# Expert up-projection reworked: paired hi/lo moving operand in one full-bank matmul, halves summed on GpSimd, GELU deferred by one tile

A Trainium2 kernel in raw Bass, reviewed for correctness before it was run.

## The reference

~~~python
import jax, jax.numpy as jnp
from jax import lax
import numpy as np
import math
D_MODEL = 1024
BATCH = 1
SEQ = 256
DEPTH = 2
CHUNK = 64
EPS = 1e-6
HEAD_DIM = 64
ATTN_WIDTH = D_MODEL // 2
ATTN_HEADS = ATTN_WIDTH // HEAD_DIM
ROPE_DIM = HEAD_DIM // 4
ROPE_THETA = 500000.0
IDX_HEADS = 4
IDX_DIM = 64
IDX_SCALE = (IDX_DIM ** -0.5) * (IDX_HEADS ** -0.5)
TOPK_MAX = 256
QBLOCK = 64
CONV_WIDTH = D_MODEL // 2
CONV_GROUPS = 8
CONV_K = 3
N_BRANCH = 2
MLP_HIDDEN = 4 * D_MODEL
PROJ_SIZES = (ATTN_WIDTH, ATTN_WIDTH, ATTN_WIDTH, IDX_HEADS * IDX_DIM, IDX_DIM, IDX_HEADS,
              CONV_WIDTH, CONV_WIDTH, CONV_WIDTH, N_BRANCH * D_MODEL)
IN_COLS = sum(PROJ_SIZES)
def rmsnorm(x, g):
    xf = x.astype(jnp.float32)
    y = xf * lax.rsqrt(jnp.mean(xf * xf, axis=-1, keepdims=True) + EPS)
    return (y * g.astype(jnp.float32)).astype(x.dtype)
def rope_tables(T):
    inv = 1.0 / (ROPE_THETA ** (jnp.arange(0, ROPE_DIM, 2, dtype=jnp.float32) / ROPE_DIM))
    ang = jnp.arange(T, dtype=jnp.float32)[:, None] * inv[None, :]
    return jnp.cos(ang), jnp.sin(ang)
def apply_partial_rope(x, cos, sin):
    half = ROPE_DIM // 2
    xr = x[..., :ROPE_DIM].astype(jnp.float32)
    x1, x2 = xr[..., :half], xr[..., half:]
    c = cos[None, :, None, :]
    s = sin[None, :, None, :]
    rot = jnp.concatenate([x1 * c - x2 * s, x2 * c + x1 * s], axis=-1)
    return jnp.concatenate([rot.astype(x.dtype), x[..., ROPE_DIM:]], axis=-1)
def dsa_attention(q, k, v, iq, ik, iw):
    B, T, H, Dh = q.shape
    topk = min(TOPK_MAX, T // 4)
    nblk = T // QBLOCK
    key_pos = jnp.arange(T)
    scale = Dh ** -0.5
    ikf = ik.astype(jnp.float32)
    def block(i):
        t0 = i * QBLOCK
        qb = lax.dynamic_slice_in_dim(q, t0, QBLOCK, axis=1)
        iqb = lax.dynamic_slice_in_dim(iq, t0, QBLOCK, axis=1).astype(jnp.float32)
        iwb = lax.dynamic_slice_in_dim(iw, t0, QBLOCK, axis=1).astype(jnp.float32)
        tpos = t0 + jnp.arange(QBLOCK)
        limit = (tpos // CHUNK + 1) * CHUNK
        admissible = key_pos[None, :] < limit[:, None]
        logits = jnp.einsum('bthd,bsd->bths', iqb, ikf)
        score = jnp.einsum('bths,bth->bts', jax.nn.relu(logits), iwb) * IDX_SCALE
        score = jnp.where(admissible[None], score, -jnp.inf)
        _, idx = lax.top_k(score, topk)
        valid = idx < limit[None, :, None]
        kg = jax.vmap(lambda kk, ii: kk[ii])(k, idx)
        vg = jax.vmap(lambda vv, ii: vv[ii])(v, idx)
        s = jnp.einsum('bthd,btkhd->bthk', qb, kg).astype(jnp.float32) * scale
        s = jnp.where(valid[:, :, None, :], s, -jnp.inf)
        p = jax.nn.softmax(s, axis=-1).astype(v.dtype)
        return jnp.einsum('bthk,btkhd->bthd', p, vg)
    out = lax.map(block, jnp.arange(nblk))
    return out.transpose(1, 0, 2, 3, 4).reshape(B, T, H * Dh)
def short_conv(xc, conv_w):
    T = xc.shape[1]
    xp = jnp.pad(xc, ((0, 0), (CONV_K - 1, 0), (0, 0)))
    out = xp[:, 0:T] * conv_w[0]
    for j in range(1, CONV_K):
        out = out + xp[:, j:j + T] * conv_w[j]
    return out
def first_inputs(seed: int = 0) -> dict:
    key = jax.random.key(seed)
    ks = jax.random.split(key, 12)
    f32 = jnp.float32
    x = jax.random.normal(ks[0], (BATCH, SEQ, D_MODEL), f32)
    norm_mix = 1.0 + 0.02 * jax.random.normal(ks[1], (DEPTH, D_MODEL), f32)
    w_in = jax.random.normal(ks[2], (DEPTH, D_MODEL, IN_COLS), f32) * D_MODEL ** -0.5
    conv_w = jax.random.normal(ks[3], (DEPTH, CONV_K, CONV_WIDTH), f32) * CONV_K ** -0.5
    w_attn_out = jax.random.normal(ks[4], (DEPTH, ATTN_WIDTH, D_MODEL), f32) * ATTN_WIDTH ** -0.5
    w_conv_out = jax.random.normal(ks[5], (DEPTH, CONV_WIDTH, D_MODEL), f32) * CONV_WIDTH ** -0.5
    w_mix_out = jax.random.normal(ks[6], (DEPTH, D_MODEL, D_MODEL), f32) * D_MODEL ** -0.5
    norm_mlp = 1.0 + 0.02 * jax.random.normal(ks[7], (DEPTH, D_MODEL), f32)
    w_mlp_up = jax.random.normal(ks[8], (DEPTH, D_MODEL, MLP_HIDDEN), f32) * D_MODEL ** -0.5
    w_mlp_down = jax.random.normal(ks[9], (DEPTH, MLP_HIDDEN, D_MODEL), f32) * MLP_HIDDEN ** -0.5
    norm_final = 1.0 + 0.02 * jax.random.normal(ks[10], (D_MODEL,), f32)
    return {"x": x, "norm_mix": norm_mix, "w_in": w_in, "conv_w": conv_w,
            "w_attn_out": w_attn_out, "w_conv_out": w_conv_out, "w_mix_out": w_mix_out,
            "norm_mlp": norm_mlp, "w_mlp_up": w_mlp_up, "w_mlp_down": w_mlp_down,
            "norm_final": norm_final}
def first_block(x, norm_mix, w_in, conv_w, w_attn_out, w_conv_out, w_mix_out,
              norm_mlp, w_mlp_up, w_mlp_down, norm_final):
    B, T, D = x.shape
    cos, sin = rope_tables(T)
    offsets = np.cumsum(PROJ_SIZES)[:-1].tolist()
    for l in range(DEPTH):
        u = rmsnorm(x, norm_mix[l])
        proj = u @ w_in[l]
        q, k, v, iq, ik, iw, cB, cC, ch, g = jnp.split(proj, offsets, axis=-1)
        q = apply_partial_rope(q.reshape(B, T, ATTN_HEADS, HEAD_DIM), cos, sin)
        k = apply_partial_rope(k.reshape(B, T, ATTN_HEADS, HEAD_DIM), cos, sin)
        v = v.reshape(B, T, ATTN_HEADS, HEAD_DIM)
        iq = apply_partial_rope(iq.reshape(B, T, IDX_HEADS, IDX_DIM), cos, sin)
        ik = apply_partial_rope(ik[:, :, None, :], cos, sin)[:, :, 0, :]
        y_attn = dsa_attention(q, k, v, iq, ik, iw) @ w_attn_out[l]
        y_conv = (cB * short_conv(cC * ch, conv_w[l])) @ w_conv_out[l]
        gates = jax.nn.sigmoid(g.reshape(B, T, N_BRANCH, D))
        merged = gates[:, :, 0] * y_attn + gates[:, :, 1] * y_conv
        x = x + merged @ w_mix_out[l]
        u = rmsnorm(x, norm_mlp[l])
        x = x + jnp.square(jax.nn.relu(u @ w_mlp_up[l])) @ w_mlp_down[l]
    return rmsnorm(x, norm_final)
DEPTH_2 = 1
N_HEADS_A = 8
N_KV_A = 2
GROUP_A = N_HEADS_A // N_KV_A
N_HEADS_B = 8
WINDOW = 128
WIN_BLOCK = 128
T5_BUCKETS = 32
T5_MAX_DIST = 128
GRID_W = 64
NA_ROWS = 8
NA_COLS = 16
PEER_HEADS = 8
PEER_KEYS = 128
N_EXPERTS = PEER_KEYS * PEER_KEYS
PEER_QDIM = 256
PEER_HALF = PEER_QDIM // 2
PEER_TOPK = 16
PEER_CHUNK = 128
NEG = -1e30
W_QA = N_HEADS_A * HEAD_DIM
W_KVA = N_KV_A * HEAD_DIM
W_B = N_HEADS_B * HEAD_DIM
D_MIX = W_QA + W_B
D_IN = W_QA + 2 * W_KVA + 3 * W_B
IN_SPLITS = [W_QA, W_QA + W_KVA, W_QA + 2 * W_KVA, W_QA + 2 * W_KVA + W_B, W_QA + 2 * W_KVA + 2 * W_B]
def rms_norm(x, g):
    xf = x.astype(jnp.float32)
    y = xf * lax.rsqrt(jnp.mean(xf * xf, axis=-1, keepdims=True) + EPS)
    return (y * g.astype(jnp.float32)).astype(x.dtype)
def modulate(h, shift, scale):
    return h * (1.0 + scale[:, None, :]) + shift[:, None, :]
def t5_bucket(rel):
    half = T5_BUCKETS // 2
    max_exact = half // 2
    ret = jnp.where(rel > 0, half, 0)
    n = jnp.abs(rel)
    nf = jnp.maximum(n, 1).astype(jnp.float32)
    large = max_exact + (jnp.log(nf / max_exact) / math.log(T5_MAX_DIST / max_exact)
                         * (half - max_exact)).astype(jnp.int32)
    large = jnp.minimum(large, half - 1)
    return ret + jnp.where(n < max_exact, n, large)
def windowed_gqa(q, k, v, sink, t5_table):
    B, S = q.shape[0], q.shape[1]
    nb = S // WIN_BLOCK
    span = WIN_BLOCK + 2 * WINDOW
    pad = ((0, 0), (WINDOW, WINDOW), (0, 0), (0, 0))
    k_pad = jnp.pad(k, pad)
    v_pad = jnp.pad(v, pad)
    i = jnp.arange(WIN_BLOCK)[:, None]
    j = jnp.arange(span)[None, :]
    rel = j - WINDOW - i
    band = jnp.abs(rel) <= WINDOW
    bias = t5_table[t5_bucket(rel)].transpose(2, 0, 1).astype(jnp.float32)
    scale = HEAD_DIM ** -0.5
    sink_f = sink.astype(jnp.float32)
    def block(b):
        qb = lax.dynamic_slice_in_dim(q, b * WIN_BLOCK, WIN_BLOCK, axis=1)
        qb = qb.reshape(B, WIN_BLOCK, N_KV_A, GROUP_A, HEAD_DIM)
        kb = lax.dynamic_slice_in_dim(k_pad, b * WIN_BLOCK, span, axis=1)
        vb = lax.dynamic_slice_in_dim(v_pad, b * WIN_BLOCK, span, axis=1)
        s = jnp.einsum('bqgrd,bkgd->bgrqk', qb, kb).astype(jnp.float32)
        s = s.reshape(B, N_HEADS_A, WIN_BLOCK, span) * scale + bias
        kpos = b * WIN_BLOCK - WINDOW + jnp.arange(span)
        valid = band & ((kpos >= 0) & (kpos < S))[None, :]
        s = jnp.where(valid, s, NEG)
        sink_col = jnp.broadcast_to(sink_f[None, :, None, None], (B, N_HEADS_A, WIN_BLOCK, 1))
        p = jax.nn.softmax(jnp.concatenate([s, sink_col], axis=-1), axis=-1)[..., :span]
        p = p.astype(v.dtype).reshape(B, N_KV_A, GROUP_A, WIN_BLOCK, span)
        o = jnp.einsum('bgrqk,bkgd->bqgrd', p, vb)
        return o.reshape(B, WIN_BLOCK, N_HEADS_A * HEAD_DIM)
    out = lax.map(block, jnp.arange(nb))
    return out.transpose(1, 0, 2, 3).reshape(B, S, N_HEADS_A * HEAD_DIM)
def neighbourhood_attention(q, k, v, rpb):
    B, S = q.shape[0], q.shape[1]
    rows = S // GRID_W
    kr = min(NA_ROWS, rows)
    q_g = q.reshape(B, rows, GRID_W, N_HEADS_B, HEAD_DIM)
    k_g = k.reshape(B, rows, GRID_W, N_HEADS_B, HEAD_DIM)
    v_g = v.reshape(B, rows, GRID_W, N_HEADS_B, HEAD_DIM)
    cols = jnp.arange(GRID_W)
    col_start = jnp.clip(cols - NA_COLS // 2, 0, GRID_W - NA_COLS)
    col_idx = col_start[:, None] + jnp.arange(NA_COLS)[None, :]
    col_off = col_idx - cols[:, None] + (NA_COLS - 1)
    scale = HEAD_DIM ** -0.5
    rpb_f = rpb.astype(jnp.float32)
    def row_block(r):
        rs = jnp.clip(r - kr // 2, 0, rows - kr)
        q_r = lax.dynamic_index_in_dim(q_g, r, axis=1, keepdims=False)
        k_band = lax.dynamic_slice_in_dim(k_g, rs, kr, axis=1)
        v_band = lax.dynamic_slice_in_dim(v_g, rs, kr, axis=1)
        k_win = k_band[:, :, col_idx]
        v_win = v_band[:, :, col_idx]
        s = jnp.einsum('bchd,bkcwhd->bhckw', q_r, k_win).astype(jnp.float32) * scale
        row_off = rs + jnp.arange(kr) - r + (NA_ROWS - 1)
        bias = rpb_f[:, row_off[None, :, None], col_off[:, None, :]]
        s = (s + bias[None]).reshape(B, N_HEADS_B, GRID_W, kr * NA_COLS)
        p = jax.nn.softmax(s, axis=-1).reshape(B, N_HEADS_B, GRID_W, kr, NA_COLS).astype(v.dtype)
        return jnp.einsum('bhckw,bkcwhd->bchd', p, v_win)
    out = lax.map(row_block, jnp.arange(rows))
    return out.transpose(1, 0, 2, 3, 4).reshape(B, S, N_HEADS_B * HEAD_DIM)
def peer(h, w_query, sub_keys, u_experts, v_experts):
    B, S, D = h.shape
    tokens = h.reshape(B * S // PEER_CHUNK, PEER_CHUNK, D)
    def chunk(xc):
        qh = (xc @ w_query).reshape(PEER_CHUNK, PEER_HEADS, PEER_QDIM)
        s1 = jnp.einsum('thd,hnd->thn', qh[..., :PEER_HALF], sub_keys[:, 0]).astype(jnp.float32)
        s2 = jnp.einsum('thd,hnd->thn', qh[..., PEER_HALF:], sub_keys[:, 1]).astype(jnp.float32)
        v1, i1 = lax.top_k(s1, PEER_TOPK)
        v2, i2 = lax.top_k(s2, PEER_TOPK)
        cand = (v1[..., :, None] + v2[..., None, :]).reshape(PEER_CHUNK, PEER_HEADS, PEER_TOPK * PEER_TOPK)
        vs, ci = lax.top_k(cand, PEER_TOPK)
        e1 = jnp.take_along_axis(i1, ci // PEER_TOPK, axis=-1)
        e2 = jnp.take_along_axis(i2, ci % PEER_TOPK, axis=-1)
        idx = e1 * PEER_KEYS + e2
        g = jax.nn.softmax(vs, axis=-1)
        u_sel = u_experts[idx]
        v_sel = v_experts[idx]
        z = jnp.einsum('td,thkd->thk', xc, u_sel)
        a = (jax.nn.gelu(z.astype(jnp.float32)) * g).astype(xc.dtype)
        return jnp.einsum('thk,thkd->td', a, v_sel)
    out = lax.map(chunk, tokens)
    return out.reshape(B, S, D)
def second_inputs(seed: int = 0) -> dict:
    key = jax.random.key(seed)
    ks = jax.random.split(key, 20)
    f32 = jnp.float32
    D = D_MODEL
    nrm = lambda k, shape, s: jax.random.normal(k, shape, f32) * s
    return {
        "x": nrm(ks[0], (BATCH, SEQ, D), 1.0),
        "c": nrm(ks[1], (BATCH, D), 1.0),
        "w_ada": nrm(ks[2], (DEPTH_2, D, 6 * D), 0.5 * D ** -0.5),
        "b_ada": nrm(ks[3], (DEPTH_2, 6 * D), 0.02),
        "norm1_g": 1.0 + nrm(ks[4], (DEPTH_2, D), 0.02),
        "w_in": nrm(ks[5], (DEPTH_2, D, D_IN), D ** -0.5),
        "sink_a": nrm(ks[6], (DEPTH_2, N_HEADS_A), 0.5),
        "t5_table": nrm(ks[7], (T5_BUCKETS, N_HEADS_A), 0.3),
        "rpb_b": nrm(ks[8], (DEPTH_2, N_HEADS_B, 2 * NA_ROWS - 1, 2 * NA_COLS - 1), 0.3),
        "out_norm_a": 1.0 + nrm(ks[9], (DEPTH_2, W_QA), 0.02),
        "out_norm_b": 1.0 + nrm(ks[10], (DEPTH_2, W_B), 0.02),
        "w_out": nrm(ks[11], (DEPTH_2, D_MIX, D), D_MIX ** -0.5),
        "norm2_g": 1.0 + nrm(ks[12], (DEPTH_2, D), 0.02),
        "w_query": nrm(ks[13], (DEPTH_2, D, PEER_HEADS * PEER_QDIM), D ** -0.5),
        "sub_keys": nrm(ks[14], (DEPTH_2, PEER_HEADS, 2, PEER_KEYS, PEER_HALF), PEER_HALF ** -0.5),
        "u_experts": nrm(ks[15], (DEPTH_2, N_EXPERTS, D), D ** -0.5),
        "v_experts": nrm(ks[16], (DEPTH_2, N_EXPERTS, D), 1.0),
        "final_g": 1.0 + nrm(ks[17], (D,), 0.02),
    }
def second_block(x, c, w_ada, b_ada, norm1_g, w_in, sink_a, t5_table, rpb_b, out_norm_a, out_norm_b,
              w_out, norm2_g, w_query, sub_keys, u_experts, v_experts, final_g):
    B, S, D = x.shape
    c_act = jax.nn.silu(c)
    for layer in range(DEPTH_2):
        ada = c_act @ w_ada[layer] + b_ada[layer]
        shift1, scale1, gate1, shift2, scale2, gate2 = jnp.split(ada, 6, axis=-1)
        h = modulate(rms_norm(x, norm1_g[layer]), shift1, scale1)
        proj = h @ w_in[layer]
        qa, ka, va, qb, kb, vb = jnp.split(proj, IN_SPLITS, axis=-1)
        o_a = windowed_gqa(qa.reshape(B, S, N_HEADS_A, HEAD_DIM),
                           ka.reshape(B, S, N_KV_A, HEAD_DIM),
                           va.reshape(B, S, N_KV_A, HEAD_DIM),
                           sink_a[layer], t5_table)
        o_b = neighbourhood_attention(qb.reshape(B, S, N_HEADS_B, HEAD_DIM),
                                      kb.reshape(B, S, N_HEADS_B, HEAD_DIM),
                                      vb.reshape(B, S, N_HEADS_B, HEAD_DIM),
                                      rpb_b[layer])
        mixed = jnp.concatenate([rms_norm(o_a, out_norm_a[layer]),
                                 rms_norm(o_b, out_norm_b[layer])], axis=-1)
        x = x + gate1[:, None, :] * (mixed @ w_out[layer])
        h2 = modulate(rms_norm(x, norm2_g[layer]), shift2, scale2)
        x = x + gate2[:, None, :] * peer(h2, w_query[layer], sub_keys[layer],
                                          u_experts[layer], v_experts[layer])
    return rms_norm(x, final_g)
def setup_inputs(seed=0):
    out = dict(first_inputs(seed))
    for name, value in second_inputs(seed + 1).items():
        if name != "x":
            out[name + "_2"] = value
    return out
def reference(
    x, norm_mix, w_in, conv_w, w_attn_out, w_conv_out, w_mix_out, norm_mlp, w_mlp_up,
    w_mlp_down, norm_final, c_2, w_ada_2, b_ada_2, norm1_g_2, w_in_2, sink_a_2, t5_table_2,
    rpb_b_2, out_norm_a_2, out_norm_b_2, w_out_2, norm2_g_2, w_query_2, sub_keys_2, u_experts_2,
    v_experts_2, final_g_2,
):
    x = first_block(
        x, norm_mix, w_in, conv_w, w_attn_out, w_conv_out, w_mix_out, norm_mlp, w_mlp_up,
        w_mlp_down, norm_final,
    )
    return second_block(
        x, c_2, w_ada_2, b_ada_2, norm1_g_2, w_in_2, sink_a_2, t5_table_2, rpb_b_2,
        out_norm_a_2, out_norm_b_2, w_out_2, norm2_g_2, w_query_2, sub_keys_2, u_experts_2,
        v_experts_2, final_g_2,
    )
_drawn_inputs = setup_inputs
def setup_inputs(seed=0):
    import zlib
    import numpy as np
    out = dict(_drawn_inputs(seed))
    spreads = {}
    factors = {'norm1_g_2': 4.387,
     'sink_a_2': 64.0,
     'out_norm_a_2': 58.667,
     'out_norm_b_2': 51.328,
     'final_g_2': 23.235,
     'norm2_g_2': 13.419}
    for name, (base, spread) in spreads.items():
        noise = np.random.default_rng([zlib.crc32(name.encode()), seed]).standard_normal(out[name].shape)
        drawn = base * np.exp(spread * noise) if base else spread * noise
        out[name] = __import__('jax').numpy.asarray(drawn.astype(out[name].dtype))
    for name, factor in factors.items():
        out[name] = (out[name] * factor).astype(out[name].dtype)
    return out
~~~

## The kernel before

This version passed the check below.

Parts that the change does not touch are left out, as marked.

~~~python
import numpy as np
from contextlib import ExitStack
import concourse.bass as bass
from concourse import mybir
F32 = mybir.dt.float32
F32R = mybir.dt.float32r
U32 = mybir.dt.uint32
ALU = mybir.AluOpType
ACT = mybir.ActivationFunctionType
AX = mybir.AxisListType
ENG = mybir.EngineType
P = 128
T, D = 256, 1024
NT, KD = T // P, D // P
LAYERS = 2
H, DH = 8, 64
W = H * DH
KW = W // P
IH = 4
TOPK = T // 4
CHUNK = 64
TAPS = 3
HID = 4 * D
KH = HID // P
ROPE, ROPE_THETA = DH // 4, 500000.0
EPS = 1e-6
WINDOW, T5_BUCKETS, T5_MAX = 128, 32, 128
GRID_W, NA_ROWS, NA_COLS = 64, 8, 16
ROWS = T // GRID_W
PH, PK, PT = 8, 128, 16
BIAS_W = T + P
T5_W = BIAS_W + P
NA_DR = 2 * ROWS - 1
ROOT_GUESS = float(0x5F3759DF)
BIG = 1e30
OUT_OF_BLOCK = -3.0e38
TAKEN = -3.4e38
PIECE = 1024
RING = 4
AHEAD = 3
N_LAYER = 60 + 2 * KH
ADA_GROUPS = 6
ADA_RING = 4
ADA_PER_LAYER = ADA_GROUPS // LAYERS
N_MIXER2 = 18 + KD
N_QUERY = 2 * PH
N_PIECES = LAYERS * N_LAYER + N_MIXER2 + N_QUERY + 2 * PK
SEL_PIECES = 8
FIRST = PH * SEL_PIECES + RING
assert N_LAYER % RING == 0 and KH - 4 == ADA_PER_LAYER * KD + 4 and KD % ADA_RING == 0
class Line:
    def __init__(self, eng, sem):
        self.eng, self.sem, self.n, self.seen = eng, sem, 0, {}
    def wait(self, *marks):
        for mark in marks:
            if mark is None:
                continue
            sem, value = mark
# ... lines 59 to 67 left out
    def go(self, marks, method, *args, **kw):
        self.wait(*marks)
        return self.done(method(*args, **kw))
    def restart(self):
        self.n, self.seen = 0, {}
def build(nc, stream, x_in, gains1, gains2, gain_cols, conv_w, w_ada, b_ada, c_cols, kept_in, rope_in, na_mask_in,
          t5_in, t5_hot, rpb_pad, sinks, sub_keys, gain_out, out):
    ctx = ExitStack()
    with ctx:
        def sb(c, name, shape, dt=F32):
            return c.enter_context(nc.sbuf_tensor(name, shape, dt))
        def sem(name):
            return ctx.enter_context(nc.semaphore(name))
        t5_dram = nc.dram_tensor("t5_by_distance", [1, H * T5_W], F32, kind="Internal").ap()
        t5_rows = nc.dram_tensor("t5_rows", [P, H * T5_W], F32, kind="Internal").ap()
        rpb_rows = nc.dram_tensor("rpb_rows", [GRID_W, H * NA_DR * P], F32, kind="Internal").ap()
        x_dram = nc.dram_tensor("x_parked", [NT, P, D], F32, kind="Internal").ap()
        ada_dram = nc.dram_tensor("ada_rows", [ADA_GROUPS, D], F32, kind="Internal").ap()
        raw = sb(ctx, "raw", [P, RING, PIECE])
        w_hi = sb(ctx, "w_hi", [P, RING, PIECE], F32R)
        w_lo = sb(ctx, "w_lo", [P, RING, PIECE], F32R)
        u_hi = sb(ctx, "u_hi", [P, KD, T], F32R)
        u_lo = sb(ctx, "u_lo", [P, KD, T], F32R)
        a_hi = sb(ctx, "a_hi", [P, 2, T], F32R)
        a_lo = sb(ctx, "a_lo", [P, 2, T], F32R)
        kept = sb(ctx, "kept", [P, 2 * P + PT])
        ident, iota, iota16 = kept[:, 0:P], kept[:, P:2 * P], kept[:, 2 * P:2 * P + PT]
        st = sb(ctx, "st", [P, 10, NT])
        rm = sb(ctx, "rm", [P, 4, NT])
        c_col, c_tmp = sb(ctx, "c_col", [P, KD]), sb(ctx, "c_tmp", [P, 2, KD])
        one, one_r = sb(ctx, "one", [P, 1]), sb(ctx, "one_r", [P, 1], F32R)
        c_col = c_col[:, :]
        bank = [ctx.enter_context(nc.psum_tensor(f"bank{i}", [P, 512], F32)) for i in range(8)]
        landed = [sem(f"landed{i}") for i in range(RING)]
        s_hi = sem("s_hi")
        s_split = sem("s_split")
        s_used = sem("s_used")
        s_relu = sem("s_relu")
        s_act = sem("s_act")
        s_kept, s_gain0, s_gain, s_cw, s_rope, s_c = (sem(n) for n in (
            "s_kept", "s_gain0", "s_gain", "s_cw", "s_rope", "s_c"))
        s_t5, s_t5w, s_t5b, s_na, s_gain2, s_sink, s_naw, s_sk = (sem(n) for n in (
            "s_t5", "s_t5w", "s_t5b", "s_na", "s_gain2", "s_sink", "s_naw", "s_sk"))
        s_wada = [sem(f"s_wada{i}") for i in range(ADA_RING)]
        s_bada = sem("s_bada")
        s_ada = sem("s_ada")
        s_ahi, s_alo = sem("s_ada_hi"), sem("s_ada_lo")
        s_asum = sem("s_ada_sum")
        s_row = sem("s_ada_row")
        s_stored = sem("s_ada_stored")
        s_free = sem("s_ada_row_free")
        s_ada1, s_ada2 = sem("s_ada_norm1"), sem("s_ada_rest")
        s_x = [sem(f"s_x{i}") for i in range(2 * NT)]
        s_t5r = sem("s_t5r")
        s_t5c = sem("s_t5c")
        s_park, s_back, s_out = sem("s_park"), sem("s_back"), sem("s_out")
        s_z = sem("s_z")
        s_chain = sem("s_chain")
        s_eq = sem("s_eq")
        s_hs = sem("s_hs")
        s_g = sem("s_g")
        s_m = sem("s_m")
        s_kept_g = sem("s_kept_g")
        s_mu = sem("s_mu")
        s_ah = sem("s_ah")
        s_al = sem("s_al")
        PE = Line(nc.tensor, sem("s_pe"))
        AC = Line(nc.scalar, sem("s_ac"))
        VE = Line(nc.vector, sem("s_ve"))
        lines = (PE, AC, VE)
        compute = bass.OrderedEngineSet([ENG.PE, ENG.Activation, ENG.DVE])
        V, S, M, G = nc.vector, nc.scalar, nc.tensor, nc.gpsimd
        at = {"piece": 0, "quads": 0}
        bank_marks = [[None, None], [None, None]]
        def dyn(k):
            return at["quads"] * k
        def split(c):
            s = c % RING
            nc.scalar.wait_ge(landed[s], dyn(16) + 16 * (c // RING + 1))
            if c >= RING:
                nc.scalar.wait_ge(s_used, dyn(RING) + (c - RING + 1))
            nc.scalar.activation(w_hi[:, s, :], raw[:, s, :], ACT.Copy).then_inc(s_hi, 1)
            nc.vector.wait_ge(s_hi, dyn(RING) + (c + 1))
            nc.vector.tensor_tensor(w_lo[:, s, :], raw[:, s, :], w_hi[:, s, :].bitcast(F32),
                                    ALU.subtract).then_inc(s_split, 1)
        def next_piece(last=False):
            c = at["piece"]
            at["piece"] = c + 1
            if not last:
                split(c + AHEAD)
            nc.tensor.wait_ge(s_split, dyn(RING) + (c + 1))
            return c % RING
        def used(instruction):
            instruction.then_inc(s_used, 1)
            return s_used, dyn(RING) + at["piece"]
        def mm3(o, lh, ll, rh, rl, start, stop):
            M.matmul(o, lh, rh, start=start, stop=False, skip_group_check=True)
            M.matmul(o, lh, rl, start=False, stop=False, skip_group_check=True)
            return M.matmul(o, ll, rh, start=False, stop=stop, skip_group_check=True)
        def piece_b(o, rhs_hi, rhs_lo, kt=KD, parts=1, last=False, ready=None):
            s = next_piece(last)
            for part in range(parts):
                for k in range(kt):
                    if ready is not None:
                        PE.wait(*ready[k])
                    col = (part * kt + k) * P
                    i = mm3(o[part], w_hi[:, s, col:col + P], w_lo[:, s, col:col + P],
                            rhs_hi[:, k, :], rhs_lo[:, k, :], k == 0, k == kt - 1)
            return used(i)
        def piece_a(o, lhs, ks, width, first, final):
            s = next_piece()
            for j, k in enumerate(ks):
                for tt in range(NT):
                    lh, ll = (u[:, k, tt * P:(tt + 1) * P] for u in lhs)
                    for n in range(width // 512):
                        col = j * width + n * 512
                        last = final and j == len(ks) - 1
                        i = mm3(o[tt][n], lh, ll, w_hi[:, s, col:col + 512],
                                w_lo[:, s, col:col + 512], first and j == 0, last)
                        if last and width == D:
                            bank_marks[tt][n] = PE.done(i) if tt + n < NT else None
            m = used(i)
            if final and width == D:
                bank_marks[NT - 1][1] = m
            return m
        def run(steps):
            for _ in steps:
                pass
        ss_marks, norm_late, junk_mark, got_sums = [], [], [None], [None]
        free = {}
# ... lines 198 to 205 left out
        def split_bank(src, hi, lo, mark, extra=()):
            m = AC.go((mark, *extra), S.activation, hi, src, ACT.Copy)
            return VE.go((m, mark), V.tensor_tensor, lo, src, hi.bitcast(F32), ALU.subtract), m
        def inverse_root(ss, width, n):
# ... lines 210 to 223 left out
        def squares(src, junk, row, marks, tt):
            for n in range(2):
                cols = slice(n * 512, (n + 1) * 512)
                m = AC.go((marks[tt][n], junk_mark[0]), S.activation, junk, src[:, tt, cols], ACT.Square,
                          accum_out=st[:, row + n, tt:tt + 1])
# ... lines 229 to 234 left out
        def add_chunk(x, tt, n, scale=None):
            b = 2 * tt + n
            cols = x[:, tt, n * 512:(n + 1) * 512]
            if scale is None:
                m = VE.go((bank_marks[tt][n],), V.tensor_tensor, cols, cols, bank[b][:, :], ALU.add)
            else:
                m = VE.go((bank_marks[tt][n], scale[1]), V.scalar_tensor_tensor, cols, bank[b][:, :],
                          scale[0][:, tt:tt + 1], cols, ALU.mult, ALU.add)
            free[b] = (m,)
            return m
        def gain_chunk(x, gain, tt, n, *marks):
            cols = slice(n * 512, (n + 1) * 512)
            return VE.go(marks, V.tensor_tensor, xn[:, tt, cols], x[:, tt, cols], gain[:, cols], ALU.mult)
        def turn_chunk(tt, n, m, ready):
            b = (6, 7, 0, 1)[2 * tt + n]
            i = transposes(b, [xn[:, tt, k * P:(k + 1) * P] for k in range(4 * n, 4 * n + 4)], (m, (s_kept, 16)))
            rows = slice(tt * P, (tt + 1) * P)
            m1 = AC.go((i,), S.activation, u_hi[:, 4 * n:4 * n + 4, rows],
                       bank[b][:, :].rearrange("p (k n) -> p k n", k=4), ACT.Copy)
            norm_late.append((b, n, tt, m1, i, ready))
        def lower_next():
            b, n, tt, m1, i, ready = norm_late.pop(0)
            rows = slice(tt * P, (tt + 1) * P)
            m = VE.go((m1, i), V.tensor_tensor, u_lo[:, 4 * n:4 * n + 4, rows],
                      bank[b][:, :].rearrange("p (k n) -> p k n", k=4),
                      u_hi[:, 4 * n:4 * n + 4, rows].bitcast(F32), ALU.subtract)
            free[b] = (m1, m)
            ready[tt][n] = (m1, m)
        def held_pieces(count, lhs, acc, steps):
            c = at["piece"]
            next_piece()
            at["piece"] += count - 1
            for tt in range(NT):
                for n in range(2):
                    cols = slice(n * 512, (n + 1) * 512)
                    for j in range(count):
                        if tt == n == 0 and j:
                            nc.tensor.wait_ge(s_split, dyn(RING) + (c + j + 1))
                        s = (c + j) % RING
                        i = mm3(acc[tt][n], *lhs(j, tt), w_hi[:, s, cols], w_lo[:, s, cols], False, j == count - 1)
                        if tt + n == NT:
                            i.then_inc(s_used, 1)
                    bank_marks[tt][n] = PE.done(i) if tt + n < NT else (s_used, dyn(RING) + (c + count))
                    next(steps, None)
            return list(range(c + AHEAD + 1, c + AHEAD + count))
# ... lines 280 to 314 left out
        SAME_GROUP = [slice(h, h + 2) for h in range(0, H, 2)]
        SAME_PARITY = [slice(h, h + 3, 2) for h in (0, 1, 4, 5)]
        def attention(tt, nk, q, k, v, bias, bias_mark, buf, o, marks, pairs, sink=None):
            p, pt = buf["p"], buf["pt"]
            mx, nm, sm, ri, es = (buf["rows"][:, j, :] for j in range(5))
            for hp in range(H // 2):
# ... lines 321 to 323 left out
                for e, h in enumerate(range(H)[pairs[hp]]):
                    i = M.matmul(bank[sbank][:, e * nk:(e + 1) * nk], q(h), k(h), start=True, stop=True,
                                 skip_group_check=True)
                m = PE.done(i)
                m = VE.go((m, *bias_mark, buf.get("p_free")), V.scalar_tensor_tensor,
# ... lines 329 to 332 left out
                if hp % 2:
                    yield
            if sink is None:
                m = VE.go((m,), V.tensor_reduce, nm, p[:, :, 0:nk], AX.X, ALU.max, negate=True)
            else:
                m = VE.go((m,), V.tensor_reduce, mx, p[:, :, 0:nk], AX.X, ALU.max)
                m = VE.go((m,), V.tensor_tensor, mx, mx, sink, ALU.max)
                m = VE.go((m,), V.tensor_scalar, nm, mx, -1.0, None, ALU.mult)
                m = VE.go((m,), V.tensor_tensor, es, sink, nm, ALU.add)
            yield
            if sink is not None:
                e_m = AC.go((m,), S.activation, es, es, ACT.Exp)
            for h in range(H):
                m1 = AC.go((m,), S.activation, p[:, h, 0:nk], p[:, h, 0:nk], ACT.Exp,
                           bias=nm[:, h:h + 1], accum_out=sm[:, h:h + 1])
                if h % 3 == 2:
                    yield
            if sink is not None:
                m = VE.go((m1, e_m), V.tensor_tensor, sm, sm, es, ALU.add)
                m = VE.go((m,), V.reciprocal, ri, sm)
            else:
                m = VE.go((m1,), V.reciprocal, ri, sm)
            yield
# ... lines 356 to 521 left out
        for layer in range(LAYERS):
            cw_m = VE.go(((s_cw, 16),), V.tensor_copy, cw[:, :, :].rearrange("p a b -> p (a b)"),
                         cw_all[:, layer, :])
            U = (u_hi, u_lo)
# ... lines 526 to 639 left out
            def side_part():
# ... lines 641 to 730 left out
                for tt in range(NT):
                    nk = (tt + 1) * P
                    def rows(tensor, h, cols):
                        return tensor[(h % 2) * DH:(h % 2 + 1) * DH, h // 2, cols]
                    yield from attention(
# ... lines 736 to 793 left out
            take(4), take(5), take(6), take(7)
            def up(q, tile, first=False):
                if not first:
                    nc.tensor.wait_ge(s_act, (tile - 2) * 3 + 1)
                m = piece_b([bank[4 + q][:, 0:T]], *U, ready=u_ready if first and q == 0 else None)
                nc.scalar.wait_ge(*m)
# ... lines 800 to 812 left out
            def down(q, tile, first):
                nc.tensor.wait_ge(s_act, tile * 3 + 3)
                s = next_piece()
                for tt in range(NT):
# ... lines 817 to 833 left out
            def ada_split(g):
                n = layer * ADA_PER_LAYER + g
                total = ada_acc[:, bass.ds(g, 1), :].rearrange("p a n -> p (a n)")
                nc.scalar.wait_ge(s_ada, n * KD + KD)
                nc.scalar.activation(ada_hi, total, ACT.Copy).then_inc(s_ahi, 1)
                nc.vector.wait_ge(s_ahi, n + 1)
                nc.vector.tensor_tensor(ada_lo, total, ada_hi.bitcast(F32), ALU.subtract).then_inc(s_alo, 1)
            def ada_sum(g):
                n = layer * ADA_PER_LAYER + g
                ones = one_r[:, 0:1].to_broadcast([P, P])
                nc.tensor.wait_ge(s_alo, n + 1)
                for half in range(2):
                    cols = slice(half * 512, (half + 1) * 512)
# ... lines 847 to 879 left out
            for n in range(ADA_PER_LAYER * KD, KH - 4):
                up(n % 2, tile0 + 4 + n)
                down(n % 2, tile0 + 2 + n, False)
            nc.tensor.wait_ge(s_act, (tile0 + KH) * 3)
            for b in (4, 5):
                free[b] = ((s_act, (layer + 1) * KH * 3),)
# ... lines 886 to 922 left out
        def load_column(j, g, done):
            G.dma_start(acol[:, j, :], ada_dram[g:g + 1, :].rearrange("a (k p) -> p (a k)", p=P),
                        allow_slow_non_contiguous=True).then_inc(done, 16)
        for j in range(2):
            load_column(j, j, s_ada1)
# ... lines 928 to 1004 left out
        U = (u_hi, u_lo)
# ... lines 1006 to 1105 left out
        def unit_b(tt):
            return unit(
# ... lines 1108 to 1111 left out
                ob_sb[:, tt, :], [(("qb", 1),), (("qb", 1),), (("qb", 3),), (("qb", 3),)],
                SAME_PARITY, (6, 4) if tt == 0 else (7, 5))
        def turned_va():
            take(7)
# ... lines 1116 to 1122 left out
        def evicted(b, dst, n, m):
            m = AC.go((m,), S.activation, dst, bank[b][:, 0:n], ACT.Copy)
            free[b] = (m,)
            return m
        def project():
            take(4)
            m = piece_b([bank[4][:, 0:T]], *U, ready=h_ready)
            got["ka"] = evicted(4, kaT[:, :], T, m)
            yield
            for f in (0, 2):
                b = 5 if f == 0 else 4
                take(b)
                piece_b([bank[b][:, 0:T]], *U)
                yield
                m = piece_b([bank[b][:, T:2 * T]], *U)
                got["qa", f] = evicted(b, qT[:, f:f + 2, :].rearrange("p a n -> p (a n)"), 2 * T, m)
                yield
            take(5)
            m = piece_b([bank[5][:, 0:T]], *U)
            got["va"] = evicted(5, vaT[:, :], T, m)
            yield
            for f in range(KW):
                b = 4 + f % 2
                take(b)
                piece_b([bank[b][:, 0:T]], *U)
                yield
                m = piece_b([bank[b][:, T:2 * T]], *U)
                AC.go((m,), S.activation, kT[:, f, :], bank[b][:, 0:T], ACT.Copy)
                m = AC.go((m,), S.activation, qbT[:, f, :], bank[b][:, T:2 * T], ACT.Copy)
                free[b] = (m,)
                got["qb", f] = m
# ... lines 1154 to 1160 left out
            for tt in range(NT):
                mv = AC.go((m,), S.activation, v_sb[:, tt, :], bank[4 + tt][:, :], ACT.Copy)
                free[4 + tt] = (mv,)
            got["vb"] = mv
# ... lines 1165 to 1177 left out
        def add_branch(kind, r, tt, n):
            cols = slice(n * 512, (n + 1) * 512)
            b = 2 * tt + n
            m = VE.go((bank_marks[tt][n], r, ada_rest, got.get(("hT", n))), V.scalar_tensor_tensor,
# ... lines 1182 to 1215 left out
        def branch_sums():
            for tt in range(NT):
                add_branch(1, r_b, tt, 0)
                yield
                add_branch(1, r_b, tt, 1)
                if not tt:
                    squares(x, space_lo[0], 5, x_marks, tt)
                yield
# ... lines 1224 to 1237 left out
        Z = sb(ctx, "Z", [P, PK * T])
        sel = sb(ctx, "sel", [P, 3, T])
        GROUP = 4
        rows_a = sb(ctx, "rows_a", [P, 2, GROUP, P])
        fresh = sb(ctx, "fresh", [P, 2, T])
        rows_b = [a[:, :, :].rearrange("p a (e n) -> p (a e) n", n=P) for a in (a_hi, a_lo)]
        qhT = Z[:, 0:N_QUERY * T].rearrange("p (f t) -> p f t", t=T)
        skT = Z[:, N_QUERY * T:N_QUERY * (T + PK)].rearrange("p (f n) -> p f n", n=PK)
        at_tail = [PH * SEL_PIECES * T]
        def tail(n):
            at_tail[0] += n
            assert at_tail[0] <= PK * T
            return Z[:, at_tail[0] - n:at_tail[0]]
        scores = tail(PH * 4 * PK).rearrange("p (h n) -> p h n", h=PH)
        hs, hs2, cand, cand2, eq = tail(512), tail(512), tail(512), tail(512), tail(512)
        val = tail(64).rearrange("p (a n) -> p a n", a=4)
# ... lines 1254 to 1258 left out
        rowcol = tail(2 * NT * P).rearrange("p (s t n) -> p s t n", s=2, t=NT)
        smx = tail(2 * NT * PH).rearrange("p (a n) -> p a n", a=2)
        AC.wait((s_park, 16))
        VE.wait((s_park, 16))
        for f in range(0, N_QUERY, 2):
            b = 4 + (f // 2) % 2
            take(b)
            piece_b([bank[b][:, 0:T]], *U, ready=h2_ready if f == 0 else None)
            m = piece_b([bank[b][:, T:2 * T]], *U)
            m = AC.go((m,), S.activation, qhT[:, f:f + 2, :].rearrange("p a n -> p (a n)"),
                      bank[b][:, :], ACT.Copy)
            free[b] = (m,)
            if f == 0:
                S.dma_start(skT, sub_keys).then_inc(s_sk, 16)
        PE.wait(m, (s_sk, 16))
        for h in range(PH):
            b = h % 4
            take(b)
            for tt in range(NT):
                for side in range(2):
                    i = M.matmul(bank[b][:, (2 * tt + side) * PK:(2 * tt + side + 1) * PK],
                                 qhT[:, 2 * h + side, tt * P:(tt + 1) * P], skT[:, 2 * h + side, :],
                                 start=True, stop=True, skip_group_check=True)
            t = PE.done(i)
            m = VE.go((t,), V.tensor_copy, scores[:, h, :], bank[b][:, :])
            free[b] = (m,)
        take(0), take(1), take(2), take(3), take(4), take(5)
        VE.wait(m)
        CH = Line(nc.vector, s_chain)
        S.sem_inc(s_z, 2)
        def expert_up(q, tile):
            nc.tensor.wait_ge(s_z, tile + 1)
            m = piece_b([bank[4 + q][:, 0:T]], *U)
            nc.scalar.wait_ge(*m)
            nc.scalar.activation(Z[:, bass.ds(tile * T, T)], bank[4 + q][:, 0:T],
                                 ACT.Gelu_apprx_tanh).then_inc(s_z, 1)
        def top16(rows_of, m):
            m0 = [m] * len(rows_of)
            for r in range(2):
                half = slice(8 * r, 8 * r + 8)
                if r:
                    for a, (src, spare, v, ix) in enumerate(rows_of):
                        m0[a] = CH.go((m0[a],), V.match_replace, spare, v[:, 0:8], src, TAKEN)
                for a, (src, spare, v, ix) in enumerate(rows_of):
                    m0[a] = CH.go((m0[a],), V.max, v[:, half], spare if r else src)
                for a, (src, spare, v, ix) in enumerate(rows_of):
                    m = CH.go((m0[a],), V.max_index, ix[:, half], v[:, half], spare if r else src)
                yield
            got["chain"] = m
        def select(h):
            m = CH.go((), V.tensor_copy, hs, scores[:, bass.ds(h, 1), :].rearrange("p a n -> p (a n)"))
            for a2 in (0, 2):
                yield from top16([(hs[:, a * PK:(a + 1) * PK], hs2[:, a * PK:(a + 1) * PK],
                                   val[:, a, :], idx[:, a, :].bitcast(U32)) for a in (a2, a2 + 1)], m)
            m = got["chain"]
            m1 = CH.go((m,), V.tensor_copy, idxf.rearrange("p t s n -> p (t s n)"),
                       idx.rearrange("p a n -> p (a n)").bitcast(U32))
# ... lines 1316 to 1329 left out
            m2 = CH.go((m,), V.tensor_scalar, pick_hl[:, 32:64].bitcast(U32), places, 15, None,
                       ALU.bitwise_and)
            CH.go((m,), V.tensor_copy, best[:, :, bass.ds(h * PT, PT)],
                  pick[:, 0, :].rearrange("p (t n) -> p t n", t=NT))
            m = CH.go((m2, m1), V.tensor_copy, pick_f, pick_hl.bitcast(U32))
            yield
            e5 = [eq.rearrange("p (t k m) -> p t k m", t=NT, k=PT),
                  cand2.rearrange("p (t k m) -> p t k m", t=NT, k=PT)]
            jobs = [(side, tt) for side in range(2) for tt in range(NT)]
            ms = [CH.go((m,), V.tensor_tensor, e5[side][:, tt],
                        pick_f[:, 32 * side + PT * tt:32 * side + PT * (tt + 1)].unsqueeze(2).to_broadcast(
                            [P, PT, PT]),
                        iota16.unsqueeze(1).to_broadcast([P, PT, PT]), ALU.is_equal)
                  for side, tt in jobs]
            yield
            ms = [CH.go((ms[n],), V.tensor_tensor, e5[side][:, tt], e5[side][:, tt],
                        idxf[:, tt, side, :].unsqueeze(1).to_broadcast([P, PT, PT]), ALU.mult)
                  for n, (side, tt) in enumerate(jobs)]
            yield
            for side in range(2):
                CH.go((ms[2 * side + 1],), V.tensor_reduce, rowcol[:, side, :, bass.ds(h * PT, PT)],
                      e5[side], AX.X, ALU.add)
                yield
        quads0, piece0 = at["quads"], at["piece"]
        with nc.Fori(0, PH, engines=compute) as h:
            at["quads"], at["piece"] = quads0 + h * (SEL_PIECES // RING), piece0
            CH.restart()
            def ups():
                for j in range(SEL_PIECES):
                    expert_up(j % 2, h * SEL_PIECES + j)
                    yield
            weave(ups(), select(h), 2)
            nc.vector.wait_ge(s_chain, CH.n)
            nc.vector.sem_clear(s_chain)
        at["quads"], at["piece"] = quads0, piece0 + PH * SEL_PIECES
        n0 = PH * SEL_PIECES
        def weigh():
            b4 = best.rearrange("p t (h k) -> p (t h) k", k=PT)
            m = VE.go((), V.tensor_tensor, cand[:, 0:NT * P].rearrange("p (g k) -> p g k", k=PT), b4,
                      b4[:, :, 0:1].to_broadcast([P, NT * PH, PT]), ALU.subtract)
            m = AC.go((m,), S.activation, best.rearrange("p t n -> p (t n)"), cand[:, 0:NT * P], ACT.Exp)
            yield
            m = VE.go((m,), V.tensor_reduce, smx[:, 0, :], b4, AX.X, ALU.add)
            m = VE.go((m,), V.reciprocal, smx[:, 1, :], smx[:, 0, :])
            m = VE.go((m,), V.tensor_tensor, b4, b4, smx[:, 1, :].unsqueeze(2).to_broadcast(
                [P, NT * PH, PT]), ALU.mult)
            yield
            PE.wait(m)
            for a, src in enumerate((best, rowcol[:, 0, :, :], rowcol[:, 1, :, :])):
                for tt in range(NT):
                    i = M.transpose(bank[a][:, tt * P:(tt + 1) * P], src[:, tt, :], ident)
            t = PE.done(i)
            yield
            for a in range(3):
                m = VE.go((t,), V.tensor_copy, sel[:, a, :], bank[a][:, 0:T])
            got["sel"] = m
            yield
        def ups2():
            for j in range(RING):
                expert_up(j % 2, n0 + j)
                yield
        scores_read = VE.done(V.memset(rows_a[:, 0, 0, 0:1], 0.0))
        AC.wait(scores_read)
        weave(ups2(), weigh())
        AC.wait(got["sel"])
        VE.wait(got["sel"])
        by_tile = Z[:, :].rearrange("p (j t) -> p j t", t=T)
        groups = T // GROUP
        def tokens(g):
            return slice(T - GROUP * (g + 1), T - GROUP * g)
        def one_hot(out, values):
            return V.tensor_tensor(out, iota.unsqueeze(1).to_broadcast([P, GROUP, P]),
                                   values.unsqueeze(2).to_broadcast([P, GROUP, P]), ALU.is_equal)
        def rows(g):
            q, cols = g % 2, tokens(g)
            if g >= 2:
                V.wait_ge(s_g, g - 1)
            one_hot(rows_a[:, q, :, :], sel[:, 1, cols]).then_inc(s_eq, 1)
            one_hot(rows_b[q], sel[:, 2, cols]).then_inc(s_eq, 1)
        def weigh_rows(g):
            q, share = g % 2, sel[:, 0, tokens(g)]
            S.wait_ge(s_eq, 2 * g + 1)
            for e in range(GROUP):
                i = S.activation(rows_a[:, q, e, :], rows_a[:, q, e, :], ACT.Copy, scale=share[:, e:e + 1])
            i.then_inc(s_hs, 1)
        def maps(g):
# ... lines 1416 to 1421 left out
            for e in range(GROUP):
                i = M.matmul(bank[6 + q][:, e * P:(e + 1) * P], rows_a[:, q, e, :], rows_b[q][:, e, :].bitcast(F32),
                             start=True, stop=True, skip_group_check=True)
            i.then_inc(s_g, 1)
        def map_of(g, tiles):
            return bank[6 + g % 2][:, :].rearrange("p (t j) -> p j t", t=GROUP)[:, tiles, :]
        def keep(g, n):
            S.wait_ge(s_g, g + 1)
            S.activation(by_tile[:, n:PK, tokens(g)], map_of(g, slice(n, PK)), ACT.Copy).then_inc(s_kept_g, 1)
        def apply(g, n):
            V.wait_ge(s_g, g + 1)
            V.wait_ge(s_z, n + 2)
            zt = by_tile[:, 0:n, tokens(g)]
            V.tensor_tensor(zt, zt, map_of(g, slice(0, n)), ALU.mult).then_inc(s_m, 1)
        def up_into_maps(step, tile, kept_groups, new):
            q, cut = tile % 2, T - GROUP * kept_groups
            M.wait_ge(s_z, tile + 1)
            m = piece_b([bank[4 + q][:, 0:T]], *U)
            for g in new:
                weigh_rows(g)
            S.wait_ge(*m)
            i = S.activation(by_tile[:, tile, 0:cut], bank[4 + q][:, 0:cut], ACT.Gelu_apprx_tanh)
            if kept_groups:
                if step > 2:
                    S.wait_ge(s_mu, step - 2)
                i = S.activation(fresh[:, q, cut:T], bank[4 + q][:, cut:T], ACT.Gelu_apprx_tanh)
            i.then_inc(s_z, 1)
        def times_kept(tile, kept_groups):
            q, cut = tile % 2, T - GROUP * kept_groups
            V.wait_ge(s_z, tile + 3)
            V.wait_ge(s_kept_g, kept_groups)
            zj = by_tile[:, tile, cut:T]
            V.tensor_tensor(zj, zj, fresh[:, q, cut:T], ALU.mult).then_inc(s_mu, 1)
        take(6), take(7)
        steps = PK - FIRST
        every = steps // (groups - steps)
        made = mapped = applied = 0
        for step in range(steps):
            tile, ready = FIRST + step, mapped
            new = range(made, min(groups, ready + 2))
            made = new.stop
            for g in new:
                rows(g)
            for g in range(applied, ready):
                keep(g, tile)
            up_into_maps(step, tile, ready, new)
            for g in range(applied, ready):
                apply(g, tile)
            applied = ready
            if step > 1:
                times_kept(tile - 1, kept_before)
            kept_before = ready
            for g in range(mapped, mapped + (2 if step % every == every - 2 else 1)):
                maps(g)
            mapped = g + 1
        assert mapped == groups
# ... lines 1478 to 1482 left out
        def weighted(q, tile, read):
            zj = Z[:, bass.ds(tile * T, T)]
            if read is not None:
                S.wait_ge(s_used, read)
            S.activation(a_hi[:, q, :], zj, ACT.Copy).then_inc(s_ah, 1)
            V.wait_ge(s_ah, tile + 1)
            V.tensor_tensor(a_lo[:, q, :], zj, a_hi[:, q, :].bitcast(F32), ALU.subtract).then_inc(s_al, 1)
        def expert_down(q, tile, first=False, last=False, more=True):
            if more:
                weighted(1 - q, tile + 1, dyn(RING) + at["piece"])
            s = next_piece(at["piece"] + AHEAD >= N_PIECES)
            M.wait_ge(s_al, tile + 1)
            for tt in range(NT):
                for n in range(2):
                    ins = mm3(acc[tt][n], a_hi[:, q, tt * P:(tt + 1) * P],
                              a_lo[:, q, tt * P:(tt + 1) * P], w_hi[:, s, n * 512:(n + 1) * 512],
                              w_lo[:, s, n * 512:(n + 1) * 512], first, last)
            return used(ins)
        acc = [[bank[0][:, :], bank[1][:, :]], [bank[2][:, :], bank[3][:, :]]]
        weighted(0, 0, None)
        for j in range(RING):
            expert_down(j % 2, j, first=j == 0)
        quads, piece = at["quads"], at["piece"]
        with nc.Fori(0, PK // RING - 2, engines=compute) as i:
            at["quads"], at["piece"] = quads + i, piece
            for j in range(RING):
# ... lines 1509 to 1525 left out
        for tt in range(NT):
            for n in range(2):
                cols = slice(n * 512, (n + 1) * 512)
                m1 = VE.go((m,), V.tensor_tensor, yo[:, tt, cols], bank[2 * tt + n][:, :], g2[:, cols],
                           ALU.mult)
# ... lines 1531 to 1535 left out
        for tt in range(NT):
            for n in range(2):
                cols = slice(n * 512, (n + 1) * 512)
                m1 = VE.go((m,), V.scalar_tensor_tensor, yo[:, tt, cols], xr[:, tt, cols],
                           st[:, 3, tt:tt + 1], gf[:, cols], ALU.mult, ALU.mult)
# ... lines 1541 to 1582 left out
def kept_table():
    row = np.arange(P, dtype=np.float32)
    return np.concatenate([np.eye(P, dtype=np.float32), np.tile(row, (P, 1)),
                           np.tile(row[:PT], (P, 1))], 1)
def rope_table():
# ... lines 1588 to 1593 left out
    for f in range(P):
        d = f % DH
        if d < ROPE:
            cos[f] = np.cos(ang[:, d % half])
            sin[f] = np.sin(ang[:, d % half]) * (-1.0 if d < half else 1.0)
            turn[f + half if d < half else f - half, f] = 1.0
    return np.concatenate([cos, cos, sin, sin, turn], 1)
def t5_table_of_distance():
# ... lines 1602 to 1613 left out
def na_column_mask():
# ... lines 1615 to 1617 left out
    return np.tile(np.where(seen, 0.0, -BIG).astype(np.float32), (2, 1))
def kernel(**inputs):
    import concourse.bacc as bacc
    from concourse.bass_utils import run_bass_kernel_spmd
    a = {k: np.asarray(v) for k, v in inputs.items()}
# ... lines 1623 to 1651 left out
    args = {k: nc.dram_tensor(k, v.shape, F32, kind="ExternalInput").ap() for k, v in arrays.items()}
    out = nc.dram_tensor("out", (T, D), F32, kind="ExternalOutput").ap()
# ... lines 1654 to 1657 left out
~~~

## The change

The up-projection of the first 68 expert tiles spent three 256-column matmuls per k-step on the hi/lo float32r split. Storing `u_hi` and `u_lo` side by side in `u_both` lets one 512-column matmul of `w_hi` produce both products, with a second 256-column matmul adding `w_lo * u_hi`, so there are fewer instructions and weight loads. ScalarE copies the bank to a staging buffer borrowed from `rows_a`, GpSimd adds the two halves into `Z`, and the GELU runs in place one tile later, so that ScalarE does not wait on the add. Two new counters, `s_late` and `s_halves`, carry the handoffs, and GpSimd joins the selection loop.

~~~diff
--- before.py
+++ after.py
@@ -85,10 +85,10 @@
         ada_dram = nc.dram_tensor("ada_rows", [ADA_GROUPS, D], F32, kind="Internal").ap()
         raw = sb(ctx, "raw", [P, RING, PIECE])
         w_hi = sb(ctx, "w_hi", [P, RING, PIECE], F32R)
         w_lo = sb(ctx, "w_lo", [P, RING, PIECE], F32R)
-        u_hi = sb(ctx, "u_hi", [P, KD, T], F32R)
-        u_lo = sb(ctx, "u_lo", [P, KD, T], F32R)
+        u_both = sb(ctx, "u_both", [P, KD, 2, T], F32R)
+        u_hi, u_lo = u_both[:, :, 0, :], u_both[:, :, 1, :]
         a_hi = sb(ctx, "a_hi", [P, 2, T], F32R)
         a_lo = sb(ctx, "a_lo", [P, 2, T], F32R)
         kept = sb(ctx, "kept", [P, 2 * P + PT])
         ident, iota, iota16 = kept[:, 0:P], kept[:, P:2 * P], kept[:, 2 * P:2 * P + PT]
@@ -121,8 +121,9 @@
         s_t5r = sem("s_t5r")
         s_t5c = sem("s_t5c")
         s_park, s_back, s_out = sem("s_park"), sem("s_back"), sem("s_out")
         s_z = sem("s_z")
+        s_halves, s_late = sem("s_halves"), sem("s_late")
         s_chain = sem("s_chain")
         s_eq = sem("s_eq")
         s_hs = sem("s_hs")
         s_g = sem("s_g")
@@ -134,9 +135,10 @@
         PE = Line(nc.tensor, sem("s_pe"))
         AC = Line(nc.scalar, sem("s_ac"))
         VE = Line(nc.vector, sem("s_ve"))
         lines = (PE, AC, VE)
-        compute = bass.OrderedEngineSet([ENG.PE, ENG.Activation, ENG.DVE])
+        compute_list = [ENG.PE, ENG.Activation, ENG.DVE]
+        compute = bass.OrderedEngineSet(compute_list)
         V, S, M, G = nc.vector, nc.scalar, nc.tensor, nc.gpsimd
         at = {"piece": 0, "quads": 0}
         bank_marks = [[None, None], [None, None]]
         def dyn(k):
@@ -172,8 +174,17 @@
                         PE.wait(*ready[k])
                     col = (part * kt + k) * P
                     i = mm3(o[part], w_hi[:, s, col:col + P], w_lo[:, s, col:col + P],
                             rhs_hi[:, k, :], rhs_lo[:, k, :], k == 0, k == kt - 1)
+            return used(i)
+        def piece_halves(b):
+            s = next_piece()
+            for k in range(KD):
+                w = slice(k * P, (k + 1) * P)
+                M.matmul(b[:, :], w_hi[:, s, w], u_both[:, k, :, :].rearrange("p a t -> p (a t)"), start=k == 0,
+                         stop=False, skip_group_check=True)
+                i = M.matmul(b[:, 0:T], w_lo[:, s, w], u_hi[:, k, :], start=False, stop=k == KD - 1,
+                             skip_group_check=True)
             return used(i)
         def piece_a(o, lhs, ks, width, first, final):
             s = next_piece()
             for j, k in enumerate(ks):
@@ -1285,14 +1296,26 @@
         take(0), take(1), take(2), take(3), take(4), take(5)
         VE.wait(m)
         CH = Line(nc.vector, s_chain)
         S.sem_inc(s_z, 2)
-        def expert_up(q, tile):
-            nc.tensor.wait_ge(s_z, tile + 1)
-            m = piece_b([bank[4 + q][:, 0:T]], *U)
+        S.sem_inc(s_late, 2)
+        G.sem_inc(s_halves, 2)
+        def expert_up(q, tile, gelu=None):
+            halves = rows_a[:, q, :, :].rearrange("p a n -> p (a n)")
+            zj = Z[:, bass.ds(tile * T, T)]
+            nc.tensor.wait_ge(s_late, tile + 1)
+            m = piece_halves(bank[4 + q])
             nc.scalar.wait_ge(*m)
-            nc.scalar.activation(Z[:, bass.ds(tile * T, T)], bank[4 + q][:, 0:T],
-                                 ACT.Gelu_apprx_tanh).then_inc(s_z, 1)
+            nc.scalar.wait_ge(s_halves, tile + 1)
+            nc.scalar.activation(halves, bank[4 + q][:, :], ACT.Copy).then_inc(s_late, 1)
+            G.wait_ge(s_late, tile + 3)
+            G.tensor_tensor(zj, halves[:, 0:T], halves[:, T:2 * T], ALU.add).then_inc(s_halves, 1)
+            if gelu is not None:
+                activated(gelu)
+        def activated(tile):
+            zj = Z[:, bass.ds(tile * T, T)]
+            nc.scalar.wait_ge(s_halves, tile + 3)
+            nc.scalar.activation(zj, zj, ACT.Gelu_apprx_tanh).then_inc(s_z, 1)
         def top16(rows_of, m):
             m0 = [m] * len(rows_of)
             for r in range(2):
                 half = slice(8 * r, 8 * r + 8)
@@ -1350,15 +1373,16 @@
                 CH.go((ms[2 * side + 1],), V.tensor_reduce, rowcol[:, side, :, bass.ds(h * PT, PT)],
                       e5[side], AX.X, ALU.add)
                 yield
         quads0, piece0 = at["quads"], at["piece"]
-        with nc.Fori(0, PH, engines=compute) as h:
+        with nc.Fori(0, PH, engines=bass.OrderedEngineSet([*compute_list, ENG.Pool])) as h:
             at["quads"], at["piece"] = quads0 + h * (SEL_PIECES // RING), piece0
             CH.restart()
             def ups():
                 for j in range(SEL_PIECES):
-                    expert_up(j % 2, h * SEL_PIECES + j)
+                    expert_up(j % 2, h * SEL_PIECES + j, h * SEL_PIECES + j - 1 if j else None)
                     yield
+                activated(h * SEL_PIECES + SEL_PIECES - 1)
             weave(ups(), select(h), 2)
             nc.vector.wait_ge(s_chain, CH.n)
             nc.vector.sem_clear(s_chain)
         at["quads"], at["piece"] = quads0, piece0 + PH * SEL_PIECES
@@ -1385,12 +1409,14 @@
             got["sel"] = m
             yield
         def ups2():
             for j in range(RING):
-                expert_up(j % 2, n0 + j)
-                yield
+                expert_up(j % 2, n0 + j, n0 + j - 1 if j else None)
+                yield
+            activated(n0 + RING - 1)
         scores_read = VE.done(V.memset(rows_a[:, 0, 0, 0:1], 0.0))
         AC.wait(scores_read)
+        G.wait_ge(*scores_read)
         weave(ups2(), weigh())
         AC.wait(got["sel"])
         VE.wait(got["sel"])
         by_tile = Z[:, :].rearrange("p (j t) -> p j t", t=T)
@@ -1452,8 +1478,10 @@
             V.wait_ge(s_kept_g, kept_groups)
             zj = by_tile[:, tile, cut:T]
             V.tensor_tensor(zj, zj, fresh[:, q, cut:T], ALU.mult).then_inc(s_mu, 1)
         take(6), take(7)
+        V.wait_ge(s_halves, FIRST + 2)
+        M.wait_ge(s_late, FIRST + 2)
         steps = PK - FIRST
         every = steps // (groups - steps)
         made = mapped = applied = 0
         for step in range(steps):
~~~

## The check

The check is the build for the chip, then a run in the instruction-level simulator with its race detector on. The run must end, and the outputs must be finite and agree with the reference within bounds. The ways it can end:

A. it passes
B. a data race: two accesses to the same memory (SBUF, PSUM or DRAM) that nothing orders, a PSUM bank conflict among them
C. a semaphore race: a wait that different increments can meet, or an increment or clear that is not ordered with a wait and can change what the wait sees
D. deadlock or hang: instructions wait on each other for ever, whether the build finds the cycle, the simulator stops, or the run times out
E. NaN or inf turns up in an output or on the way
F. wrong values: finite, but they differ from the reference by more than the check allows
G. a read of memory that was never written or still holds another tile's data, or an access out of bounds
H. the build refuses the kernel: no space, an operand or instruction that the hardware rules do not allow, or a check of the builder such as low-precision accumulation
I. the chip stops the program with an error

## The review, before the run

**`rows_a` as staging buffer (highest risk).** The buffer has gained two users. ScalarE writes `rows_a[:, q]` with the bank copy, and GpSimd reads it in `G.tensor_tensor(zj, halves[:, 0:T], halves[:, T:2 * T], ...)`.

- Copy against the earlier add: `wait_ge(s_halves, tile + 1)` means that add tile-2 is done, because add t leaves `s_halves` at t+3. Safe.
- Add against its copy: `G.wait_ge(s_late, tile + 3)`. Safe.
- Later `one_hot` writes: `V.wait_ge(s_halves, FIRST + 2)` is 70, which all 68 adds reach. Safe.

An older VectorE write remains: `scores_read = VE.done(V.memset(rows_a[:, 0, 0, 0:1], 0.0))`. It was a harmless marker while `rows_a` was idle. Now it hits column 0 of the q=0 staging half, last used by tile 62.

What orders it after GpSimd's add of tile 62?

- VectorE's last cross-engine wait in the loop is the `s_hi` wait in `split(c + AHEAD)`, issued by `expert_up` of tile 63.
- ScalarE raises that `s_hi` before copy 63 and before `activated(62)`.
- By then ScalarE has passed `activated(61)`, which waits for `s_halves` 64, so only add 61 is known done. Add 62 raises the count to 65.
- The first ScalarE wait for 65 is in `activated(62)`, after that split. VectorE learns nothing of it.
- `select` runs on `s_chain`, which only VectorE drives.

The loop exit should not help either. The old code has this very marker to hold ScalarE behind VectorE's reads of `scores`, which suggests that `Fori` gives no barrier. `G.wait_ge(*scores_read)` orders the next adds after the memset, not the memset after the previous add. So VectorE's write and GpSimd's read of the same bytes are unordered. In practice the add may well finish first and the values may be right, but a happens-before detector should report the pair. Moving the marker off `rows_a`, or making VectorE wait for `s_halves` 65 first, would close it.

**Banks 4 and 5.** PE waits for `s_late` tile+1, so copy tile-2 is done. After the loop, `M.wait_ge(s_late, FIRST + 2)` covers the last copies. Safe.

**Z.** Tiles 0–23 overlay `qhT` and `skT`. PE's score reads precede `s_used`, then the ScalarE copy, then `s_late`, then GpSimd's write. Tiles 64–67 overlay only `scores`, and both GpSimd and ScalarE wait for `scores_read`. GELU t waits for `s_halves` t+3. `apply` still waits for `s_z` n+2, so the GELU of tile n-1 is done.

**Semaphores.** `s_late` is raised only by ScalarE and `s_halves` only by GpSimd, each starting at 2. Both count monotonically across trips, with 64 increments in the loop and four after it. GELU calls also total 68, counting the trailing `activated`. No mixed sources found.

**Deadlock.** ScalarE's copy t needs add t-2, and its GELU t-1 needs add t-1, which needs copy t-1, already issued. No cycle.

**PSUM arithmetic.** The start matmul at k=0 covers all 512 columns, so its clear precedes the `w_lo` accumulation. Columns 256–511 never get `stop`, but `skip_group_check=True` is set, and the Trainium skill's PSUM page says the last-matmul flag has no observable effect. The sum is the same three products, rounded slightly differently.

**Shapes and build.** `u_both` takes the same 16 KiB as before. The visible slices of the `u_hi` and `u_lo` views stay legal; a hidden flattening of (k t) would fail, but none is visible. GpSimd touches only SBUF. The loop's engine set includes Pool for its dynamic offsets.

**Least trust:** the VectorE memset into `rows_a[:, 0, 0, 0:1]` between the loop and `ups2`.

Chances: A 14%, B 73%, C 2%, D 2%, E 1%, F 2%, G 1%, H 4%, I 1%.

Forecast: B.

## The result

The version failed with a data race.

~~~text
RaceCondition: Single-core race (core 0)
WRITE(rows_a) without proper synchronization with prior op READ(rows_a) which is Pool instruction #187, but this WRITE is only synchronized with Pool instructions through #186.
Prior Instruction I-10311 :  PL TensorTensor out=[dt.float32@Z_set:R[Pool_tmp_10316][[32768, 128], [1, 256]]] in=[dt.float32@rows_a_set:[[1024, 128], [1, 256]], dt.float32@rows_a_set+256:[[1024, 128], [1, 256]]] op=AluOpType.add  update:S[s_halves]++1
Current Instruction I-10404 : DVE Memset out=[dt.float32@rows_a_set:[[1024, 128], [1, 1]]] mode=Const constant=0  update:S[s_ve]++1
  Fi
~~~

## The repair

A later version passed the same check. Against the failing version:

~~~diff
--- before.py
+++ after.py
@@ -1407,19 +1407,19 @@
             for a in range(3):
                 m = VE.go((t,), V.tensor_copy, sel[:, a, :], bank[a][:, 0:T])
             got["sel"] = m
             yield
         def ups2():
             for j in range(RING):
                 expert_up(j % 2, n0 + j, n0 + j - 1 if j else None)
                 yield
             activated(n0 + RING - 1)
-        scores_read = VE.done(V.memset(rows_a[:, 0, 0, 0:1], 0.0))
+        scores_read = VE.done(V.memset(fresh[:, 0, 0:1], 0.0))
         AC.wait(scores_read)
         G.wait_ge(*scores_read)
         weave(ups2(), weigh())
         AC.wait(got["sel"])
         VE.wait(got["sel"])
         by_tile = Z[:, :].rearrange("p (j t) -> p j t", t=T)
         groups = T // GROUP
         def tokens(g):
             return slice(T - GROUP * (g + 1), T - GROUP * g)
~~~

## Why

The fault is an old line that the change gave new readers. `scores_read = VE.done(V.memset(rows_a[:, 0, 0, 0:1], 0.0))` writes one element per partition so that `s_ve` marks VectorE's progress past its reads of `scores`. In the version before, the printed code otherwise used `rows_a` only later, for the one-hot maps. The change makes `rows_a[:, q, :, :]` a staging buffer: ScalarE copies the bank into it, and GpSimd reads it in `G.tensor_tensor(zj, halves[:, 0:T], halves[:, T:2 * T], ALU.add)`.

The tool names exactly these two. The prior read is the Pool add, with inputs `rows_a_set` and `rows_a_set+256`. `rows_a` has 1024 elements per partition and the q=1 half begins at 512, so this is a q=0 add. Its output address is a register, which fits the loop rather than the static tiles of `ups2`. The memset writes `rows_a_set` at offset 0, the first element that this add reads.

The count runs as follows. The loop covers 8 × 8 = 64 tiles, 0 to 63, and tile parity picks the half, so the last q=0 add is tile 62. `s_halves` starts at 2, so add t leaves it at t + 3.

- ScalarE's order near the end is: copy 62, `activated(61)` (waits for 64, so add 61 is done), the split issued in tile 63's call, for the piece three ahead (raises `s_hi`), copy 63, `activated(62)` (waits for 65), `activated(63)`.
- Among the printed lines, VectorE's last wait on another engine is the `s_hi` wait of that split. It proves add 61 and not add 62.
- The first ScalarE wait for 65 comes after that `s_hi`, and no printed VectorE line waits on another engine between that split and the memset.
- The waits on `s_chain` concern VectorE's own work.

VectorE is therefore one add short when it reaches the memset. Add 63 is unproven too, but it reads the other half. This agrees with "only synchronized with Pool instructions through #186" against a read at #187.

The two waits after the memset, `AC.wait(scores_read)` and `G.wait_ge(*scores_read)`, order later ScalarE and GpSimd work behind it. They cannot order it behind an earlier GpSimd read.

The repair changes one line: the marker now writes `fresh[:, 0, 0:1]`. In the printed code `fresh` is first used by `up_into_maps`, on ScalarE, which has already waited for `scores_read`. No printed GpSimd line touches it. The conflicting access is gone, so this is a cure and not a silenced check. The mark keeps its purpose, since it is still a VectorE instruction behind the `scores` reads. The remaining VectorE writes to `rows_a` are the one-hots, which sit behind `V.wait_ge(s_halves, FIRST + 2)`, that is 70, the count after all 68 adds. No other line of the repair differs, so the paired matmul, the deferred GELU and the `s_late` and `s_halves` counts stand unchanged in the version that passed. The deferral did help to leave VectorE one add short: with `activated(62)` straight after copy 62, the wait for 65 would have come before that split.

Making VectorE wait for `s_halves` 65 before the old memset should also close it (not run).

The evidence does not settle how the tool numbers Pool instructions, nor does the message print a tile number. `weave` and part of `select` are not printed, so the claim that they give VectorE no later wait rests on agreement with the message.

## On a chip

It could do harm: the skill's architecture page says the engines run in parallel and that unsynchronised access to the same memory is a real hazard. If the memset landed before GpSimd read tile 62's staging half, token 0 of that tile would lose its main partial sum, on every partition, without an error. By the code, ScalarE's copy and VectorE's subtract of the last split lie between copy 62 and the memset, so the add may well finish first, but nothing makes it; no chip run is shown.

## The review in hindsight

The review was right, on the line and on the engine pair. The step that decided it was asking "What orders it after GpSimd's add of tile 62?" and following VectorE's last `s_hi` wait back through ScalarE to `s_halves` 64, one short of the 65 needed. It also saw that `G.wait_ge(*scores_read)` points the wrong way in time for this hazard. Its first suggested remedy, moving the marker off `rows_a`, is what the repair does.

One soft spot: it stated VectorE's last cross-engine wait flatly, although `weave` and some of `select` are left out. It argued the absence of a barrier at the loop exit only from the old code's use of the marker. The tool's message agrees with both.

## What to carry to other kernels

When an existing buffer is borrowed for a new purpose, list every old access to it, including dummy writes that exist only to raise a semaphore; a write that was harmless on an idle buffer can become a hazard once another engine uses the buffer. A wait placed after a write orders only later work, so for each such write find the wait before it that proves the earlier reads and writes of those bytes by other engines done. When a consumer is deferred by one tile, count the value that the other engines have really seen at the loop's end, since it can be one short of the last use.
